# A change to a kernel

A Trainium2 kernel in Tile. Each change is traced through the code before it is run; then its result is given, and at the end why.

## The inputs

From the reference program:

~~~python
D_MODEL = 1024
BATCH = 1
SEQ = 256
DEPTH = 2
GRID_W = 64
CTX_LEN = 256
N_MIXERS = 2
NORM_EPS = 1e-6
RW_HEAD = 64
RW_HEADS = D_MODEL // RW_HEAD
DECAY_LORA = 64
AAA_LORA = 64
GATE_LORA = 128
LNX_EPS = 64e-5
DA_HEADS = 8
DA_HEAD = D_MODEL // (2 * DA_HEADS)
QBLOCK = 128
ROPE_BASE = 10000.0
ROPE_FREQS = DA_HEAD // 4
N_GROUPS = 4
EXPERTS_PER_GROUP = 8
TOP_K_IN_GROUP = 2
D_EXPERT = D_MODEL // 4
kernel_name = 'hybrid_rwkv7_diffattn_hmoe_prefix_dit'
~~~

The reference program's inputs, by name, type and shape:

~~~text
x: float32 [1, 256, 1024]
c: float32 [1, 1024]
ctx: float32 [1, 256, 1024]
c_ctx: float32 [1024]
norm1_g: float32 [2, 1024]
norm2_g: float32 [2, 1024]
w_mod: float32 [2, 1024, 6144]
b_mod: float32 [2, 6144]
rw_mu: float32 [1, 6, 1024]
rw_w_rkv: float32 [1, 3, 1024, 1024]
rw_w0: float32 [1, 2, 1024]
rw_w1: float32 [1, 2, 1024, 64]
rw_w2: float32 [1, 2, 64, 1024]
rw_a0: float32 [1, 2, 1024]
rw_a1: float32 [1, 2, 1024, 64]
rw_a2: float32 [1, 2, 64, 1024]
rw_g1: float32 [1, 1024, 128]
rw_g2: float32 [1, 128, 1024]
rw_k_k: float32 [1, 1024]
rw_k_a: float32 [1, 1024]
rw_r_k: float32 [1, 16, 64]
rw_lnx_g: float32 [1, 1024]
rw_lnx_b: float32 [1, 1024]
rw_w_o: float32 [1, 1024, 1024]
da_w_qkv: float32 [1, 1024, 3072]
da_q_norm_g: float32 [1, 64]
da_k_norm_g: float32 [1, 64]
da_lam_q1: float32 [1, 64]
da_lam_k1: float32 [1, 64]
da_lam_q2: float32 [1, 64]
da_lam_k2: float32 [1, 64]
da_subln_g: float32 [1, 128]
da_w_o: float32 [1, 1024, 1024]
moe_router_g: float32 [2, 1024, 4]
moe_router_g_b: float32 [2, 4]
moe_router_e: float32 [2, 4, 1024, 8]
moe_router_e_b: float32 [2, 4, 8]
moe_w_gate: float32 [2, 4, 8, 1024, 256]
moe_w_up: float32 [2, 4, 8, 1024, 256]
moe_w_down: float32 [2, 4, 8, 256, 1024]
~~~

## The kernel

This version passes the check below. Parts that the changes do not touch are left out, as marked.

~~~python
import math
from contextlib import ExitStack
import numpy as np
import concourse.bass as bass
import concourse.tile as tile
from concourse import mybir
F32 = mybir.dt.float32
F32R = mybir.dt.float32r
BF16 = mybir.dt.bfloat16
I32 = mybir.dt.int32
AF = mybir.ActivationFunctionType
OP = mybir.AluOpType
AX = mybir.AxisListType
PSUM = bass.MemoryType.PSUM
P = 128
# ... lines 16 to 19 left out
CH = 64
NCH = T // CH
# ... lines 22 to 25 left out
def _vec_layout():
    names = ["n1_0", "n2_0", "n1_1", "n2_1"] + [f"mu{j}" for j in range(6)]
    names += ["w0_0", "w0_1", "a0_0", "a0_1", "k_k", "k_a", "r_k", "lnx_g", "lnx_b"]
    for i, n in enumerate(names):
# ... lines 30 to 33 left out
def _cols(v):
    return np.asarray(v).reshape(KT, P).T
def _kpack(w):
    k, n = w.shape
    return w.reshape(k // P, P, n).transpose(1, 0, 2)
def pack(inp):
    g = {k: np.asarray(v) for k, v in inp.items()}
    a = {}
    xa = np.concatenate([g["ctx"][0], g["x"][0]], axis=0)
    a["xT"] = _kpack(xa.T)
    a["cT"] = np.stack([_cols(g["c_ctx"]), _cols(g["c"][0])], axis=2)
    vec = {
        "n1_0": g["norm1_g"][0], "n2_0": g["norm2_g"][0], "n1_1": g["norm1_g"][1], "n2_1": g["norm2_g"][1],
        "w0_0": g["rw_w0"][0, 0], "w0_1": g["rw_w0"][0, 1], "a0_0": g["rw_a0"][0, 0], "a0_1": g["rw_a0"][0, 1],
        "k_k": g["rw_k_k"][0], "k_a": g["rw_k_a"][0], "r_k": g["rw_r_k"][0].reshape(-1),
# ... lines 49 to 52 left out
    a["vecs"] = np.concatenate([_cols(vec[n]) for n in _VEC_NAMES], axis=1)
    a["bmod"] = np.stack([g["b_mod"][i].reshape(48, P).T for i in range(2)], axis=1)
    a["wmod"] = g["w_mod"].reshape(2, KT, P, 3, 2048).transpose(0, 3, 1, 2, 4)
    w1 = g["rw_w1"][0].transpose(1, 0, 2).reshape(D, P)
    a1 = g["rw_a1"][0].transpose(1, 0, 2).reshape(D, P)
    a["lora1"] = np.stack([_kpack(w1), _kpack(a1), _kpack(g["rw_g1"][0])], axis=1)
    a["lora2"] = np.stack([g["rw_w2"][0].reshape(P, D), g["rw_a2"][0].reshape(P, D), g["rw_g2"][0]], axis=1)
    a["wrkv"] = g["rw_w_rkv"][0].reshape(3, KT, P, 4, 256).transpose(0, 3, 2, 1, 4)
    a["wo0"] = g["rw_w_o"][0].reshape(KT, P, 4, 256).transpose(2, 1, 0, 3)
    a["wqkv"] = g["da_w_qkv"][0].reshape(KT, P, 12, 256).transpose(2, 1, 0, 3)
    a["wo1"] = g["da_w_o"][0].reshape(KT, P, 4, 256).transpose(2, 1, 0, 3)
    a["dav"] = np.stack([np.tile(g["da_q_norm_g"][0], 2), np.tile(g["da_k_norm_g"][0], 2), g["da_subln_g"][0]], axis=1)
    a["dal"] = np.stack([g["da_lam_q1"][0], g["da_lam_q2"][0], g["da_lam_k1"][0], g["da_lam_k2"][0]], axis=1)
    a["rope"] = _rope()
    for i in range(2):
        rt = np.concatenate([g["moe_router_g"][i], g["moe_router_e"][i].transpose(1, 0, 2).reshape(D, 32)], axis=1)
        rb = np.concatenate([g["moe_router_g_b"][i], g["moe_router_e_b"][i].reshape(32)])
        a[f"wrt{i}"] = _kpack(rt)
        a[f"brt{i}"] = np.broadcast_to(rb, (P, 36))
    gate = g["moe_w_gate"].reshape(2, 32, KT, P, 256)
    up = g["moe_w_up"].reshape(2, 32, KT, P, 256)
    gu = np.concatenate([gate, up], axis=4).transpose(0, 1, 3, 2, 4).reshape(2, 32, P, KT * 512)
    dn = g["moe_w_down"].reshape(2, 32, 2, P, D).transpose(0, 1, 3, 2, 4).reshape(2, 32, P, 2 * D)
    a["wexp"] = np.concatenate([gu, dn], axis=3)
    a["consts"], a["consts2"] = _consts()
    return {k: np.ascontiguousarray(v) for k, v in a.items()}
def _rope():
    row = np.repeat(np.arange(NC_ // 64), 64)
    col = np.tile(np.arange(64), NC_ // 64)
    inv = np.float32(10000.0) ** (-np.arange(16, dtype=np.float32) / np.float32(16))
    ang = np.stack([row, col], -1).astype(np.float32)[:, :, None] * inv
    cos, sin = np.cos(ang), np.sin(ang)
    C = np.ones((P, T), np.float32)
    S = np.zeros((P, T), np.float32)
    sw = np.zeros((P, P), np.float32)
    for r in range(P):
# ... lines 89 to 91 left out
        S[r, NC_:] = sin[:, ax, f] * (-1 if hf == 0 else 1)
        sw[r ^ 16, r] = 1
    return np.concatenate([C, S, sw], axis=1)
CST = {}
SCAN_CST = ("mup", "id2", "mgk0", "mgk1", "qm", "eye", "smask")
def _consts():
    i = np.arange(P)
    c = {}
    c["ident"] = np.eye(P)
    c["ones"] = np.ones((P, P))
    c["blk"] = (i[:, None] // 64 == i[None, :] // 64).astype(np.float64)
    sel = np.zeros((P, 8))
# ... lines 104 to 107 left out
    r64 = i % 64
    col = np.arange(64)
    up = (col[None, :] > r64[:, None])
    upi = (col[None, :] >= r64[:, None])
    lo = (col[None, :] < r64[:, None])
    loi = (col[None, :] <= r64[:, None])
    c["mup"] = up
    c["id2"] = (col[None, :] == r64[:, None])
    c["mgk0"] = np.concatenate([up, upi], 1)
    c["mgk1"] = np.concatenate([lo, loi], 1)
# ... lines 118 to 127 stand in the diff
    c["r4"] = np.broadcast_to(4.0 - np.arange(4), (P, 4))
    c["r8"] = np.broadcast_to(8.0 - np.arange(8), (P, 8))
    c["iota"] = np.broadcast_to(np.arange(128.0), (P, 128))
    c["thr"] = np.broadcast_to(np.arange(1, 8) * 64.0, (P, 7))
    c["er"] = np.broadcast_to(np.arange(32.0), (P, 32))
    c["pidx"] = i[:, None]
    c["e64"] = np.broadcast_to(np.arange(32.0) * 64, (P, 32))
    c["tri"] = (i[:, None] < i[None, :])
    parts = []
    for which in range(2):
        off = 0
        out = []
        for n, v in c.items():
# ... lines 141 to 145 left out
            out.append(v)
        parts.append(np.concatenate(out, 1))
    return parts
_consts()
class Prog:
# ... lines 151 to 157 left out
    def cst(self, n):
        i, o, w = CST[n]
        return (self.consts, self.consts2)[i][:, o:o + w]
# ... lines 161 to 165 left out
    def gemv_steps(self, layer, b, wpool, pspool, spool, tags=(("gv_ps", 1), ("gv_pm", 1)), wb=2, cut=1,
                   rtag="gv_rows"):
        nc = self.nc
        ps = pspool.tile([P, 512], F32, name="gv_ps", tag=tags[0][0], bufs=tags[0][1])
        n = 4 // cut
        for k in range(KT):
            for u in range(cut):
                w = wpool.tile([P, 512 * n], F32, name="wmod", tag="wmod", bufs=wb)
                nc.sync.dma_start(w, self.A["wmod"][layer, b, k, :, u * 512 * n:(u + 1) * 512 * n])
                for g in range(n):
                    gq = u * n + g
                    nc.tensor.matmul(ps[32 * gq:32 * gq + 32, :], self.cst_c[:, k, :], w[:, g * 512:(g + 1) * 512],
                                     start=(k == 0), stop=(k == 7))
                yield
        rows = spool.tile([P, 512], F32, name="gv_rows", tag=rtag, bufs=1)
        nc.scalar.copy(rows, ps)
        yield
        pm = pspool.tile([P, 4, 4, 2], F32, name="gv_pm", tag=tags[1][0], bufs=tags[1][1])
        for s in range(4):
            nc.tensor.matmul(pm[:, s].rearrange("p g r -> p (g r)"), rows[:, s * P:(s + 1) * P],
                             self.cst("sel"), start=True, stop=True)
# ... lines 187 to 191 left out
    def build(self):
        tc, nc, A = self.tc, self.nc, self.A
        with ExitStack() as es:
# ... lines 195 to 217 left out
            for i, n in enumerate(["w0_0", "w0_1", "a0_0", "a0_1"]):
# ... lines 219 to 244 left out
    def rstd(self, ss_ps, pool, n, width, eps_col, tag):
        nc = self.nc
        sd = pool.tile([P, width], F32, name=tag + "_sd", tag=tag + "_sd", bufs=1)
        nc.scalar.activation(sd, ss_ps, AF.Sqrt, bias=self.epsc[:, eps_col:eps_col + 1], scale=1.0 / n)
# ... lines 249 to 251 left out
    def rwkv(self):
        tc, nc, A = self.tc, self.nc, self.A
        with ExitStack() as es:
# ... lines 255 to 257 left out
            self.id2 = self.cst("id2")
# ... lines 259 to 272 left out
            xp = self.es.enter_context(tc.tile_pool(name="xp", bufs=1, side="right"))
            self.X1 = xp.tile([P, KT, T], F32, name="X1")
            self.H2 = xp.tile([P, KT, T], F32, name="H2")
            segs = ((0, slice(0, NC_)), (1, slice(NC_, T)))
# ... lines 277 to 282 left out
    def rwkv_features(self):
        tc, nc, A = self.tc, self.nc, self.A
        RS, wh, ah, gh, l2 = self.rw
        with ExitStack() as es:
# ... lines 287 to 289 left out
            pp = es.enter_context(tc.tile_pool(name="f_ps", bufs=2, space=PSUM))
# ... lines 291 to 293 left out
            for k in range(KT):
                sq = sp.tile([P, T], F32, name="sq", tag="sq")
                nc.scalar.activation(sq, xT[:, k, :], AF.Square)
                nc.tensor.matmul(ss, self.cst("ones"), sq, start=(k == 0), stop=(k == 7))
            rs = self.rstd(ss, mp, D, T, 0, "n1")
            with tc.tile_pool(name="f_wm", bufs=4) as wm:
# ... lines 300 to 311 left out
            for k in range(KT):
                t = sp.tile([P, T], F32, name="xn", tag="sq")
                nc.vector.tensor_tensor(t, xT[:, k, :], rs, OP.mult)
                for s in range(2):
                    nc.scalar.activation(H[:, k, s, 1:NC_ + 1], t[:, s * NC_:(s + 1) * NC_], AF.Identity,
                                         bias=sh[:, k, s:s + 1], scale=sc1[:, k, s:s + 1])
# ... lines 318 to 328 left out
            nc.scalar.copy(ah, lps[1])
            nc.scalar.activation(gh, lps[2], AF.Tanh, scale=0.5)
# ... lines 331 to 333 left out
            for j in (1, 0, 2):
# ... lines 335 to 340 left out
                for pq in range(4):
                    w = wp.tile([P, KT, 256], F32, name="wr", tag="wr", bufs=3)
                    nc.sync.dma_start(w, A["wrkv"][j, pq])
                    for h in range(2):
                        p = pq * 2 + h
                        ps = pp.tile([P, T], F32, name="prj", tag="prj", bufs=2)
                        for k in range(KT):
                            nc.tensor.matmul(ps, w[:, k, h * P:(h + 1) * P], mx[:, k, :], start=(k == 0),
                                             stop=(k == 7))
                        o = sp.tile([P, T], F32, name="rkv_o", tag="rkv_o", bufs=3)
                        nc.scalar.copy(o, ps)
                        nc.sync.dma_start(RS[p, :, j, :], o)
                        if j == 1:
                            sq = sp.tile([P, T], F32, name="ksq", tag="sq")
                            nc.scalar.activation(sq, ps, AF.Square, scale=self.vec("k_k", p))
                            s2 = pp.tile([P, T], F32, name="kss", tag="lora", bufs=3)
                            nc.tensor.matmul(s2, self.cst("blk"), sq, start=True, stop=True)
# ... lines 358 to 360 left out
                            nc.sync.dma_start(RS[p, :, 3, :], kk)
    def rwkv_scan(self):
        with self.tc.manual_schedule(engines={mybir.EngineType.PE}):
            self.rwkv_scan_body()
    def rwkv_scan_body(self):
        tc, nc, A = self.tc, self.nc, self.A
        RS, wh, ah, gh, l2 = self.rw
        order = [list(range(8)), [3, 2, 1, 0, 7, 6, 5, 4]]
        ident = self.cst("ident")
        HS = (slice(0, 64), slice(64, 128))
        with ExitStack() as es:
            sb = es.enter_context(tc.tile_pool(name="s_sb", bufs=1))
            ps = es.enter_context(tc.tile_pool(name="s_ps", bufs=1, space=PSUM))
            LXs = [sb.tile([P, 2, NCH, CH], F32, name=f"LX{i}") for i in range(2)]
            for lx in LXs:
                for h in range(2):
                    nc.gpsimd.memset(lx[64 * h + 32:64 * h + 64, 0, :, 0:32], 0.0)
                    nc.gpsimd.memset(lx[64 * h:64 * h + 32, 1, :, 32:64], 0.0)
            EPs = [sb.tile([P, 2, NCH, CH + 1], F32, name=f"EP{z}") for z in range(2)]
            for ep in EPs:
                nc.gpsimd.memset(ep[:, :, :, 0:1], 1.0)
            def pair(o, a, b, start, stop=True):
                for hs in HS:
                    nc.tensor.matmul(o[hs], a[hs], b[hs], start=start, stop=stop, skip_group_check=True)
            def c3(t):
                return t.rearrange("p (c t) -> p c t", t=CH)
            def feats(p, st):
                rk = sb.tile([P, 4, T], F32, name="rkvk", tag="rkvk", bufs=2)
                nc.sync.dma_start(rk, RS[p])
                F = sb.tile([P, 2, NCH, P], F32, name="F", tag="F", bufs=3)
                BKT = sb.tile([P, 2, NCH, P], F32, name="BKT", tag="BKT", bufs=2)
                E = sb.tile([P, 2, NCH], F32, name="E", tag="E", bufs=3)
                f2 = sb.tile([P, 2, T], F32, name="f2", tag="f2", bufs=1)
                st.update(V=rk[:, 2, :], F=F, BKT=BKT, E=E)
                for z in range(2):
                    zs = HS[z]
                    pw = ps.tile([P, T], F32, name="pw", tag="mm", bufs=1)
                    nc.tensor.matmul(pw, l2[zs, 0, p * P:(p + 1) * P], wh[zs, :], start=True, stop=True)
                    sw = sb.tile([P, T], F32, name="sw", tag="sw", bufs=1)
                    nc.scalar.activation(sw, pw, AF.Tanh, bias=self.hb[:, z, p:p + 1], scale=0.5)
                    nc.gpsimd.tensor_scalar(sw, sw, 0.5, 0.5, op0=OP.mult, op1=OP.add)
                    yield
                    pa = ps.tile([P, T], F32, name="pa", tag="mm", bufs=1)
                    nc.tensor.matmul(pa, l2[zs, 1, p * P:(p + 1) * P], ah[zs, :], start=True, stop=True)
                    at = sb.tile([P, T], F32, name="at", tag="at", bufs=1)
                    nc.scalar.activation(at, pa, AF.Tanh, bias=self.hb[:, 2 + z, p:p + 1], scale=0.5)
                    gs = sb.tile([P, T], F32, name="gs", tag="gs", bufs=1)
                    nc.vector.tensor_tensor_scan(gs, self.cst("smask"), sw, 0.0, OP.mult, OP.add)
                    yield
                    kd = f2[:, z, :]
                    nc.scalar.activation(kd, at, AF.Identity, bias=self.ka1[:, p:p + 1], scale=self.kah[:, p:p + 1])
                    nc.gpsimd.tensor_tensor(kd, kd, rk[:, 1, :], OP.mult)
                    nc.vector.scalar_tensor_tensor(at, at, 1.0, rk[:, 3, :], op0=OP.add, op1=OP.mult)
                    yield
                    ep, em = EPs[z][:, 0], EPs[z][:, 1]
                    nc.scalar.activation(em[:, :, 1:CH + 1], c3(gs), AF.Exp, scale=-DECAY)
                    nc.scalar.activation(ep[:, :, 1:CH + 1], c3(gs), AF.Exp, scale=DECAY)
                    nc.gpsimd.tensor_copy(E[:, z, :], em[:, :, CH])
                    xc, inc = slice(0, CH), slice(1, CH + 1)
                    er, ea, eb = (em[:, :, inc], em[:, :, xc], ep[:, :, inc]) if z == 0 else \
                        (ep[:, :, xc], ep[:, :, inc], em[:, :, xc])
                    yield
                    nc.vector.tensor_tensor(F[:, z, :, 0:64], c3(rk[:, 3, :]), ea, OP.mult)
                    nc.gpsimd.tensor_tensor(BKT[:, z, :, 64:128], c3(kd), eb, OP.mult)
                    yield
                    nc.vector.scalar_tensor_tensor(BKT[:, z, :, 0:64], c3(at), -0.5, eb, op0=OP.mult, op1=OP.mult)
                    yield
                    nc.vector.tensor_tensor(F[:, z, :, 64:128], c3(rk[:, 0, :]), er, OP.mult)
                    yield
                s = sb.tile([P, T], F32, name="bs", tag="gs", bufs=1)
                nc.gpsimd.tensor_tensor(s, f2[:, 0, :], f2[:, 1, :], OP.add)
                nc.vector.scalar_tensor_tensor(s, s, self.vec("r_k", p), rk[:, 0, :], op0=OP.mult, op1=OP.mult)
                yield
                pb = ps.tile([P, T], F32, name="pb", tag="mm", bufs=1)
                nc.tensor.matmul(pb, self.cst("blk"), s, start=True, stop=True)
                bv = sb.tile([P, T], F32, name="bv", tag="bv", bufs=3)
                nc.vector.tensor_tensor(bv, pb, rk[:, 2, :], OP.mult)
                st["bv"] = bv
                yield
            def gram_n(p, st):
                F, BKT = st["F"], st["BKT"]
                NN = sb.tile([P, 2, NCH, CH], F32, name="NN", tag="NN", bufs=1)
                st["NN"] = NN
                up = self.cst("mup")[:, None, :].to_broadcast([P, NCH, CH])
                for z in range(2):
                    g = ps.tile([P, NCH, CH], F32, name="gn", tag="g", bufs=3)
                    for c in range(NCH):
                        a, b = F[:, z, c, 0:64], BKT[:, z, c, 0:64]
                        if z == 0:
                            a, b = b, a
                        pair(g[:, c, :], a, b, True)
                        if c % 4 == 3:
                            yield
# ... lines 454 to 460 stand in the diff
                    if c == 3:
# ... lines 462 to 504 stand in the diff
                st["LX"] = LX
                n = NN.rearrange("p z c t -> p t (z c)")
# ... lines 507 to 513 stand in the diff
                    if q == 0:
                        nc.vector.tensor_scalar(L, W, qm[:, 0:1], None, op0=OP.mult)
# ... lines 516 to 522 stand in the diff
                    nc.vector.tensor_tensor(tv, L[:, s + 1:32, s:s + 1].to_broadcast([P, m, w]),
                                            X[:, s:s + 1, 0:w].to_broadcast([P, m, w]), OP.mult)
                    nc.vector.tensor_tensor(X[:, s + 1:32, 0:w], X[:, s + 1:32, 0:w], tv, OP.add)
                    yield
                DD = sb.tile([P, 2, T], F32, name="DD", tag="W", bufs=1)
                Dd = DD[:, 0, :].rearrange("p (c d q) -> p c d q", d=2, q=16)
                nc.vector.transpose(Dd.rearrange("p c d q -> p c (d q)"), X.rearrange("p t c -> p c t"))
                Dv = Dd.rearrange("p c d q -> p q (c d)")
                DT = DD[:, 1, :].rearrange("p (t c) -> p t c", c=32)
                nc.vector.transpose(DT, Dv)
                yield
                yield
                tp = ps.tile([P, 16, 32], F32, name="tl", tag="g", bufs=3)
                Q = [(slice(64 * h, 64 * h + 32), slice(64 * h + 32, 64 * h + 64)) for h in range(2)]
                for j in range(16):
                    z, c = j // 8, j % 8
                    for h, (q0, q1) in enumerate(Q):
                        nc.tensor.matmul(tp[q1, j, :], NN[q0, z, c, 32:64], Dv[q0, j, :], start=True, stop=True,
                                         tile_position=(64 * h, 64 * h + 32))
                    if j % 8 == 7:
                        yield
                TL = sb.tile([P, T], F32, name="TL", tag="X", bufs=1).rearrange("p (t c) -> p t c", c=32)
                for q0, q1 in Q:
                    nc.scalar.copy(TL[q1], tp[q1])
                yield
                for q0, q1 in Q:
                    nc.vector.tensor_copy(LX[q0, 0, :, 0:32], DT[q0, 0:8, :])
                    nc.vector.tensor_copy(LX[q1, 0, :, 32:64], DT[q1, 0:8, :])
                    nc.vector.tensor_copy(LX[q0, 1, :, 0:32], Dv[q0, 8:16, :])
                    nc.vector.tensor_copy(LX[q1, 1, :, 32:64], Dv[q1, 8:16, :])
                yield
                xp = ps.tile([P, 2, NCH, 32], F32, name="xp", tag="g", bufs=3)
                for c in range(NCH):
                    for h, (q0, q1) in enumerate(Q):
                        nc.tensor.matmul(xp[q0, 0, c, :], TL[q1, c, :], DT[q1, c, :], start=True, stop=True,
                                         tile_position=(64 * h + 32, 64 * h))
                        nc.tensor.matmul(xp[q1, 1, c, :], DT[q1, 8 + c, :], TL[q1, 8 + c, :], start=True, stop=True,
                                         tile_position=(64 * h + 32, 64 * h + 32))
                    if c == 3:
                        yield
                for q0, q1 in Q:
                    nc.scalar.copy(LX[q0, 0, :, 32:64], xp[q0, 0])
# ... lines 565 to 614 stand in the diff
            def finish(p, st):
                py = st["py"]
                y = sb.tile([P, T], F32, name="y", tag="y", bufs=1)
                nc.scalar.copy(y, py)
                if "y" in self.dbg:
                    nc.sync.dma_start(self.dbg["y"][:, p, :], y)
                yield
                pm = ps.tile([P, T], F32, name="pm", tag="mm", bufs=1)
                nc.tensor.matmul(pm, self.cst("blk"), y, start=True, stop=True)
                nc.vector.scalar_tensor_tensor(y, pm, -1.0 / 64, y, op0=OP.mult, op1=OP.add)
                yield
                sq = sb.tile([P, T], F32, name="ysq", tag="ysq", bufs=1)
                nc.scalar.activation(sq, y, AF.Square)
                yield
                pv = ps.tile([P, T], F32, name="pv", tag="mm", bufs=1)
                nc.tensor.matmul(pv, self.cst("blk"), sq, start=True, stop=True)
                nc.scalar.activation(sq, pv, AF.Ln, bias=self.epsc[:, 2:3], scale=1.0 / 64)
                nc.scalar.activation(sq, sq, AF.Exp, scale=-0.5)
                yield
                nc.vector.tensor_tensor(y, y, sq, OP.mult)
                yield
                nc.scalar.activation(y, y, AF.Identity, bias=self.vec("lnx_b", p), scale=self.vec("lnx_g", p))
                nc.gpsimd.tensor_tensor(y, y, st["bv"], OP.add)
                yield
                pg = ps.tile([P, T], F32, name="pg", tag="mm", bufs=1)
# ... lines 640 to 642 left out
                yield
            def gemv(bank):
                yield from self.gemv_steps(*bank, sb, ps, sb, (("gv", 1), ("mm", 1)), cut=2, rtag="ysq")
            def run(main, subs):
                subs = [[g, n, a, b, 0] for g, n, a, b in subs]
                i = 0
                for _ in main:
                    for s in subs:
# ... lines 651 to 656 left out
                for s in subs:
# ... lines 658 to 661 left out
            sts = [{} for _ in range(KT)]
            def before(i):
                yield from gram_n(i, sts[i])
                yield from solve(i, sts[i])
            for _ in feats(0, sts[0]):
                pass
            run(before(0), [(grams(0, sts[0]), 26, 0, 30), (feats(1, sts[1]), 16, 0, 40)])
            for i in range(KT):
                subs = []
                if i > 0:
                    subs.append((finish(i - 1, sts[i - 1]), 7, 0, 14))
                if i + 1 < KT:
                    subs.append((before(i + 1), 49, 0, 47))
                    subs.append((grams(i + 1, sts[i + 1]), 26, 2, 36))
                if i + 2 < KT:
                    subs.append((feats(i + 2, sts[i + 2]), 16, 8, 46))
                if i < len(banks):
                    subs.append((gemv(banks[i]), 17, 4, 44))
                run(chain(i, sts[i]), subs)
            for _ in finish(KT - 1, sts[KT - 1]):
                pass
    def out_proj(self, ztile, wname, layer, seg_cols, X1, H2, gname, TT, load_res):
        tc, nc, A = self.tc, self.nc, self.A
        sc = self.scale_cols(layer, gname, 4, f"sc2_{layer}")
        sh = self.modcols(layer, 3)
        m2 = self.modcols(layer, 2)
        with ExitStack() as es:
            wp = es.enter_context(tc.tile_pool(name="o_w", bufs=3))
            sp = es.enter_context(tc.tile_pool(name="o_s", bufs=2))
            pp = es.enter_context(tc.tile_pool(name="o_ps", bufs=2, space=PSUM))
# ... lines 692 to 694 left out
            for pq in range(4):
                w = wp.tile([P, KT, 256], F32, name="wo", tag="wo")
                nc.sync.dma_start(w, A[wname][pq])
                for h in range(2):
                    p = pq * 2 + h
                    ps = pp.tile([P, TT], F32, name="o_prj", tag="prj", bufs=2)
                    for k in range(KT):
                        nc.tensor.matmul(ps, w[:, k, h * P:(h + 1) * P], ztile[:, k, :], start=(k == 0),
                                         stop=(k == 7))
                    for s, cs in seg_cols:
                        nc.vector.scalar_tensor_tensor(X1[:, p, cs], ps[:, cs], m2[:, p, s:s + 1], X1[:, p, cs],
# ... lines 706 to 708 left out
                    nc.tensor.matmul(ss, self.cst("ones"), sq, start=(p == 0), stop=(p == 7))
            rs = self.rstd(ss, sp, D, TT, 0, "n2")
            for p in range(KT):
                nc.vector.tensor_tensor(H2[:, p, :], X1[:, p, :], rs, OP.mult)
                for s, cs in seg_cols:
                    nc.scalar.activation(H2[:, p, cs], H2[:, p, cs], AF.Identity, bias=sh[:, p, s:s + 1],
                                         scale=sc[:, p, s:s + 1])
    def attention(self):
        tc, nc, A = self.tc, self.nc, self.A
        X1, H2 = self.X1, self.H2
        ident = self.cst("ident")
        li = 0.8 - 0.6 * math.exp(-0.3)
        segs = ((0, slice(0, NC_)), (1, slice(NC_, T)))
        with ExitStack() as es:
            ap = es.enter_context(tc.tile_pool(name="a_p", bufs=1))
            Z1 = ap.tile([P, KT, NC_], F32, name="Z1")
            with ExitStack() as es2:
                pp = es2.enter_context(tc.tile_pool(name="a_ps", bufs=2, space=PSUM))
# ... lines 727 to 730 left out
                C, S, SW = rope[:, 0:T], rope[:, T:2 * T], rope[:, 2 * T:]
# ... lines 732 to 738 left out
                nc.tensor.matmul(lp, self.cst("ones")[0:64, :], pr, start=True, stop=True)
# ... lines 740 to 747 left out
                for k in range(KT):
                    sq = sp.tile([P, T], F32, name="a_sq", tag="sq")
                    nc.scalar.activation(sq, X1[:, k, :], AF.Square)
                    nc.tensor.matmul(ss, self.cst("ones"), sq, start=(k == 0), stop=(k == 7))
# ... lines 752 to 755 left out
                for k in range(KT):
                    nc.vector.tensor_tensor(H1[:, k, :], X1[:, k, :], rs, OP.mult)
                    for s, cs in segs:
                        nc.scalar.activation(H1[:, k, cs], H1[:, k, cs], AF.Identity, bias=sh[:, k, s:s + 1],
                                             scale=sc[:, k, s:s + 1])
# ... lines 761 to 764 left out
                def rnorm(ps_in, n, width, tag):
                    r = sp.tile([P, width], F32, name=tag, tag=tag)
                    nc.scalar.activation(r, ps_in, AF.Ln, bias=self.epsc[:, 0:1], scale=1.0 / n)
                    nc.scalar.activation(r, r, AF.Exp, scale=-0.5)
                    return r
                for which, dstT, n0 in ((1, Kt, 0), (0, Qt, NC_)):
                    w_ = T - n0
                    for pq in range(4):
                        w = wp.tile([P, KT, 256], F32, name="wq", tag="wq")
                        nc.sync.dma_start(w, A["wqkv"][which * 4 + pq])
                        for h in range(2):
                            p = pq * 2 + h
                            ps = pp.tile([P, w_], F32, name="a_prj", tag="prj", bufs=2)
                            for k in range(KT):
                                nc.tensor.matmul(ps, w[:, k, h * P:(h + 1) * P], H1[:, k, n0:T], start=(k == 0),
                                                 stop=(k == 7))
                            sq = sp.tile([P, w_], F32, name="q_sq", tag="sq")
                            nc.scalar.activation(sq, ps, AF.Square)
                            rw = sp.tile([P, w_], F32, name="q_raw", tag="q_raw")
                            nc.scalar.activation(rw, ps, AF.Copy, scale=dav[:, which:which + 1])
                            s2 = pp.tile([P, w_], F32, name="q_ss", tag="aux", bufs=2)
                            nc.tensor.matmul(s2, self.cst("blk"), sq, start=True, stop=True)
# ... lines 787 to 790 left out
                            nc.vector.tensor_tensor(t, sw, S[:, n0:T], OP.mult)
# ... lines 792 to 794 left out
                for pq in range(4):
                    w = wp.tile([P, KT, 256], F32, name="wq", tag="wq")
                    nc.sync.dma_start(w, A["wqkv"][8 + pq])
                    for i in range(4):
                        ps = pp.tile([P, 256], F32, name="v_prj", tag="prj", bufs=2)
                        for k in range(KT):
                            nc.tensor.matmul(ps, H1[:, k, i * P:(i + 1) * P], w[:, k, :], start=(k == 0), stop=(k == 7))
                        nc.scalar.copy(V1[:, i, pq * 256:(pq + 1) * 256], ps)
                for h in range(8):
                    AT = sp.tile([P, 4, 2, P], F32, name="AT", tag="AT")
                    for qt in range(2):
                        pe = []
                        zz = sp.tile([P, 2], F32, name="zz", tag="zz")
                        for m in range(2):
                            ms = slice(64 * m, 64 * m + 64)
# ... lines 810 to 812 left out
                            nc.vector.tensor_reduce(mx, scp, AX.X, OP.max)
                            nc.vector.tensor_scalar(mx, mx, -0.125, None, op0=OP.mult)
                            e = sp.tile([P, T], F32, name="pe", tag="pe", bufs=4)
                            nc.scalar.activation(e, scp, AF.Exp, bias=mx, scale=0.125, accum_out=zz[:, m:m + 1])
                            pe.append(e)
# ... lines 818 to 823 left out
                        for kt in range(4):
                            nc.tensor.transpose(tp[:, kt, :], pe[0][:, kt * P:(kt + 1) * P], ident)
                        nc.scalar.copy(AT[:, :, qt, :], tp)
# ... lines 827 to 833 left out
                    nc.tensor.matmul(s2, self.cst("ones"), sq, start=True, stop=True)
# ... lines 835 to 838 left out
            self.out_proj(Z1, "wo1", 1, ((1, slice(0, NC_)),), self.X1, self.H2, "n2_1", NC_, None)
            self.dump("x3", self.X1)
    def moe(self, layer, TT):
# ... lines 842 to 845 left out
        ident = self.cst("ident")
        with ExitStack() as es:
            mp = es.enter_context(tc.tile_pool(name=f"m{layer}", bufs=1))
            wp = es.enter_context(tc.tile_pool(name=f"m{layer}w", bufs=3))
            pp = es.enter_context(tc.tile_pool(name=f"m{layer}p", bufs=1, space=PSUM))
# ... lines 851 to 866 left out
            nc.vector.tensor_tensor(lg, lp, brt[:, None, :].to_broadcast([P, NT, 36]), OP.add)
# ... lines 868 to 870 left out
            def bc(t, n):
                return t[:, :, None].to_broadcast([P, NT, n])
            def first_max(vals, mx, rc, n, name):
                eq = st(name + "q", NT, n)
                nc.vector.tensor_tensor(eq, vals, bc(mx, n), OP.is_ge)
                nc.vector.tensor_tensor(eq, eq, self.cst(rc)[:, None, :].to_broadcast([P, NT, n]), OP.mult)
                m = st(name + "m", NT)
                nc.vector.tensor_reduce(m, eq, AX.X, OP.max)
# ... lines 879 to 883 left out
            nc.vector.tensor_reduce(gm, gl, AX.X, OP.max)
# ... lines 885 to 889 left out
            nc.vector.tensor_reduce(gz, ge, AX.X, OP.add)
            te = st("te", NT, 4, 8)
            nc.vector.tensor_tensor(te, lg[:, :, 4:36].rearrange("p n (g e) -> p n g e", e=8),
                                    ohg[:, :, :, None].to_broadcast([P, NT, 4, 8]), OP.mult)
            el = st("el", NT, 8)
            nc.vector.tensor_reduce(el, te.rearrange("p n g e -> p n e g"), AX.X, OP.add)
            m1 = st("m1", NT)
            nc.vector.tensor_reduce(m1, el, AX.X, OP.max)
# ... lines 898 to 901 left out
            nc.vector.tensor_reduce(m2, el2, AX.X, OP.max)
# ... lines 903 to 913 left out
            for j, oh in enumerate((oh1, oh2)):
                m = st(f"M{j}", NT, 4, 8)
                nc.vector.tensor_tensor(m, ohg[:, :, :, None].to_broadcast([P, NT, 4, 8]),
                                        oh[:, :, None, :].to_broadcast([P, NT, 4, 8]), OP.mult)
                Ms.append(m.rearrange("p n g e -> p n (g e)"))
# ... lines 919 to 926 left out
            for i in range(NT):
                for j in range(i + 1):
                    nc.tensor.matmul(rp[:, i, :], self.cst("tri" if j == i else "ones"), M[:, j, :], start=(j == 0),
                                     stop=(j == i))
            rank = st("rank", NT, 32)
            nc.scalar.copy(rank, rp)
# ... lines 933 to 937 left out
            for i in range(NT):
                nc.tensor.matmul(cp_, self.cst("ones"), M[:, i, :], start=(i == 0), stop=(i == NT - 1))
# ... lines 940 to 942 left out
            nc.vector.tensor_tensor(B, cnt[:, :, None].to_broadcast([P, 32, NI]),
                                    self.cst("thr")[:, None, 0:NI].to_broadcast([P, 32, NI]), OP.is_gt)
# ... lines 945 to 1004 left out
            xp = es.enter_context(tc.tile_pool(name=f"m{layer}x", bufs=1, side="right"))
# ... lines 1006 to 1150 left out
~~~

## The check

Each version is built for the chip and then run in the instruction-level simulator with its race detector on. The run must end, and the outputs must be finite and agree with the reference within bounds. A version can fail by a data race, a semaphore race, a deadlock, NaN or inf, wrong values, a read of memory that it has not written, or a refusal by the build. The simulator fills memory that was never written with NaN and refuses most reads of bytes that still belong to an earlier tile. Tile gives a tile its slot at its first write; tiles of one tag take their slots in the order in which the code first writes them, while other ready work may be reordered; a deadlock over slots is found when the kernel is built. The race detector takes semaphore waits and drains, with what follows from them, as order. Queue order serves between TensorE's matmuls and transposes, except in the row-tile case below; on another engine it does not order a compute instruction's write after an earlier compute instruction's read, whatever the distance. It also counts as data races, when nothing orders them, two engines on one PSUM bank and 32-partition quadrant, reads included; two matmuls from different row tiles of one tiling mode into one bank and quadrant; and two Pool instructions in which different Q7 cores both read or both write the same 16 partitions, the cores being counted from each operand's start partition. A wait on an engine's compute instruction covers its earlier compute instructions. Most reads of SBUF or PSUM bytes last written under another tensor's name are refused, padding included.

## Change 1, to the kernel above

~~~diff
--- before.py
+++ after.py
@@ -118,10 +118,7 @@
     q = (i // 32) % 2
     c["qm"] = np.stack([q == 0, q == 1], 1)
     dup = (i % 32) // 16
-    eye = np.zeros((P, 32, 16))
-    for t in range(32):
-        eye[dup == t % 2, t, t // 2] = 1
-    c["eye"] = eye.reshape(P, 512)
+    c["eye"] = np.repeat(np.stack([dup == 0, dup == 1], 1), 16, axis=1)
     sm = np.ones((P, T))
     sm[:, ::CH] = 0
     c["smask"] = sm
@@ -454,7 +451,8 @@
                     nc.vector.tensor_tensor(NN[:, z], g, up, OP.mult)
             def grams(p, st):
                 F, BKT, V = st["F"], st["BKT"], st["V"]
-                VT = sb.tile([P, NCH, CH], F32, name="VT", tag="VT", bufs=2)
+                VT = sb.tile([P, NCH, CH], F32, name="VT", tag="VT", bufs=1)
+                UV = sb.tile([P, 2, NCH, 2, CH], F32, name="UV", tag="UV", bufs=2)
                 vt = ps.tile([P, NCH, CH], F32, name="vt", tag="g", bufs=3)
                 for c in range(NCH):
                     pair(vt[:, c, :], V[:, c * CH:(c + 1) * CH], self.id2, True)
@@ -462,43 +460,51 @@
                         yield
                 nc.scalar.copy(VT, vt)
                 yield
-                GK = sb.tile([P, 2, NCH, P], F32, name="GK", tag="GK", bufs=2)
-                AB = sb.tile([P, 2, NCH, CH], F32, name="AB", tag="AB", bufs=2)
+                vt2 = ps.tile([P, NCH, CH], F32, name="vt2", tag="g", bufs=3)
+                for c in range(NCH):
+                    nc.tensor.matmul(vt2[64:128, c, :], V[0:64, c * CH:(c + 1) * CH], self.id2[0:64], start=True, stop=True)
+                for z in range(2):
+                    nc.scalar.copy(UV[64:128, z, :, 1, :], vt[64:128])
+                yield
+                for z in range(2):
+                    nc.scalar.copy(UV[64:128, z, :, 0, :], vt2[64:128])
+                AR = sb.tile([P, 2, NCH, 2, CH], F32, name="AR", tag="AR", bufs=2)
                 BK = sb.tile([P, 2, NCH, P], F32, name="BK", tag="BK", bufs=2)
                 AV = sb.tile([P, 2, NCH, CH], F32, name="AV", tag="AV", bufs=2)
+                st.update(UV=UV, AR=AR, BK=BK, AV=AV)
                 for z in range(2):
-                    mk = self.cst(f"mgk{z}")[:, None, :].to_broadcast([P, 4, P])
-                    for cg in range(2):
-                        c4 = slice(cg * 4, cg * 4 + 4)
-                        g = ps.tile([P, 4, P], F32, name="gk", tag="g", bufs=3)
-                        for ci in range(4):
-                            pair(g[:, ci, :], BKT[:, z, cg * 4 + ci, 64:128], F[:, z, cg * 4 + ci, :], True)
-                            if ci % 2:
-                                yield
-                        nc.vector.tensor_tensor(GK[:, z, c4, :], g, mk, OP.mult)
+                    AK = sb.tile([P, NCH, CH], F32, name="AK", tag="AK", bufs=1)
+                    mk, mr = (self.cst(f"mgk{z}")[:, None, o:o + CH].to_broadcast([P, NCH, CH]) for o in (0, CH))
+                    g = ps.tile([P, NCH, CH], F32, name="ak", tag="g", bufs=3)
+                    for c in range(NCH):
+                        pair(g[:, c, :], BKT[:, z, c, 64:128], F[:, z, c, 0:64], True)
+                        if c % 4 == 3:
+                            yield
+                    nc.vector.tensor_tensor(AK, g, mk, OP.mult)
                     for cg in range(2):
                         c4 = slice(cg * 4, cg * 4 + 4)
                         g = ps.tile([P, 4, P], F32, name="tp", tag="g", bufs=3)
                         for ci in range(4):
-                            for q in range(2):
-                                pair(g[:, ci, HS[q]], BKT[:, z, cg * 4 + ci, HS[q]], self.id2, True)
+                            nc.tensor.matmul(g[:, ci, :], BKT[:, z, cg * 4 + ci, :], ident, start=True, stop=True)
                             if ci % 2:
                                 yield
                         nc.scalar.copy(BK[:, z, c4, :], g)
+                        g = ps.tile([P, 4, 2, CH], F32, name="ar", tag="g", bufs=3)
+                        for ci in range(4):
+                            c = cg * 4 + ci
+                            for h in range(2):
+                                nc.tensor.matmul(g[:, ci, h, :], BKT[HS[h], z, c, :], F[HS[h], z, c, 64:128], start=True,
+                                                 stop=True)
+                            if ci % 2:
+                                yield
+                        nc.vector.tensor_tensor(AR[:, z, c4].rearrange("p c h t -> p (c h) t"),
+                                                g.rearrange("p c h t -> p (c h) t"), mr, OP.mult)
                     g = ps.tile([P, NCH, CH], F32, name="av", tag="g", bufs=3)
                     for c in range(NCH):
-                        pair(g[:, c, :], GK[:, z, c, 0:64], VT[:, c, :], True)
+                        pair(g[:, c, :], AK[:, c, :], VT[:, c, :], True)
                         if c % 4 == 3:
                             yield
                     nc.scalar.copy(AV[:, z], g)
-                    g = ps.tile([P, NCH, CH], F32, name="ab", tag="g", bufs=3)
-                    for c in range(NCH):
-                        pair(g[:, c, :], BKT[:, z, c, 0:64], F[:, z, c, 64:128], True)
-                        if c % 4 == 3:
-                            yield
-                    nc.vector.tensor_tensor(AB[:, z], g, self.cst(f"mgk{z}")[:, None, 64:128].to_broadcast(
-                        [P, NCH, CH]), OP.mult)
-                st.update(VT=VT, GK=GK, AB=AB, BK=BK, AV=AV)
             def solve(p, st):
                 NN = st["NN"]
                 LX = LXs[p % 2]
@@ -507,7 +513,10 @@
                 L = sb.tile([P, 2, T], F32, name="L", tag="L", bufs=1).rearrange("p a (b c) -> p (a b) c", c=32)
                 qm = self.cst("qm")
                 X = sb.tile([P, T], F32, name="X", tag="X", bufs=1).rearrange("p (t c) -> p t c", c=16)
-                nc.gpsimd.tensor_copy(X.rearrange("p t c -> p (t c)"), self.cst("eye"))
+                Xf = X.rearrange("p t c -> p (t c)")
+                nc.gpsimd.memset(Xf, 0.0)
+                for d in range(2):
+                    nc.gpsimd.tensor_copy(Xf[:, 16 * d::33], self.cst("eye")[:, 16 * d:16 * d + 16])
                 for q in range(2):
                     W = sb.tile([P, 2, T], F32, name="W", tag="W", bufs=1).rearrange("p a (b c) -> p (a b) c", c=32)
                     nc.vector.transpose(W, n[:, 32 * q:32 * q + 32, None, :].to_broadcast([P, 32, 2, 16]))
@@ -516,7 +525,7 @@
                     else:
                         nc.vector.scalar_tensor_tensor(L, W, qm[:, 1:2], L, op0=OP.mult, op1=OP.add)
                     yield
-                tmp = sb.tile([P, 256], F32, name="xt", tag="xt", bufs=1)
+                tmp = sb.tile([P, 144], F32, name="xt", tag="xt", bufs=1)
                 for s in range(31):
                     m, w = 31 - s, s // 2 + 1
                     tv = tmp[:, 0:m * w].rearrange("p (m w) -> p m w", w=w)
@@ -565,50 +574,53 @@
                     nc.scalar.copy(LX[q1, 1, :, 0:32], xp[q1, 1])
                 yield
             def chain(p, st):
-                F, VT, GK, AB, BK, AV, LX, E = (st[n] for n in ("F", "VT", "GK", "AB", "BK", "AV", "LX", "E"))
-                SU = sb.tile([P, 2, NCH, 2, CH], F32, name="SU", tag="SU", bufs=1)
+                F, UV, AR, BK, AV, LX, E = (st[n] for n in ("F", "UV", "AR", "BK", "AV", "LX", "E"))
+                S = sb.tile([P, 2, NCH, CH], F32, name="S", tag="S", bufs=1)
                 py = ps.tile([P, T], F32, name="py", tag="py", bufs=1)
                 st["py"] = py
                 nc.vector.memset(py, 0.0)
                 def ys(i, z):
                     c = order[z][i]
                     o = py[:, c * CH:(c + 1) * CH]
-                    pair(o, VT[:, c, :], GK[:, z, c, 64:128], False, False)
                     if i > 0:
-                        pair(o, SU[:, z, c, 0, :], F[:, z, c, 64:128], False, False)
-                    pair(o, SU[:, z, c, 1, :], AB[:, z, c, :], False, False)
+                        pair(o, S[:, z, c, :], F[:, z, c, 64:128], False, False)
+                    for h in range(2):
+                        nc.tensor.matmul(o[HS[h]], UV[:, z, c, h, :], AR[:, z, c, h, :], start=False, stop=False,
+                                         skip_group_check=True)
                 pcs, bss = [None, None], [None, None]
                 for i in range(8):
                     for z in range(2):
                         c = order[z][i]
-                        pc = ps.tile([P, 3, CH], F32, name=f"pc{z}", tag=f"pc{z}", bufs=1)
+                        pc = ps.tile([P, 4, CH], F32, name=f"pc{z}", tag=f"pc{z}", bufs=1)
                         pcs[z] = pc
                         if i > 0:
-                            pair(pc[:, 0, :], F[:, z, c, 0:64], SU[:, z, c, 0, :], True)
+                            pair(pc[:, 0, :], F[:, z, c, 0:64], S[:, z, c, :], True, False)
                             bs = sb.tile([P, CH], F32, name="bs", tag=f"Bs{z}", bufs=2)
                             nc.vector.tensor_tensor(bs, pc[:, 0, :], AV[:, z, c, :], OP.add)
+                            if i < 7:
+                                pair(pc[:, 3, :], self.id2, S[:, z, c, :], False, False)
                         else:
                             bs = AV[:, z, c, :]
                         bss[z] = bs
-                        if i < 7:
-                            pair(pc[:, 2, :], BK[:, z, c, 64:128], VT[:, c, :], i == 0, False)
-                            if i > 0:
-                                pair(pc[:, 2, :], self.id2, SU[:, z, c, 0, :], False, False)
                         yield
                     for z in range(2):
                         c = order[z][i]
-                        pair(pcs[z][:, 1, :], LX[:, z, c, :], bss[z], False)
-                        nc.scalar.copy(SU[:, z, c, 1, :], pcs[z][:, 1, :])
+                        for h in range(2):
+                            nc.tensor.matmul(pcs[z][0:64, 1 + h, :], LX[HS[h], z, c, :], bss[z][HS[h]], start=(i == 0),
+                                             stop=False, skip_group_check=True)
+                        nc.scalar.copy(UV[0:64, z, c], pcs[z][0:64, 1:3, :])
                         if i > 0:
                             ys(i - 1, z)
                         yield
                     for z in range(2):
                         c = order[z][i]
                         if i < 7:
-                            pair(pcs[z][:, 2, :], BK[:, z, c, 0:64], SU[:, z, c, 1, :], False)
+                            for h in range(2):
+                                nc.tensor.matmul(pcs[z][HS[h], 3, :], BK[:, z, c, HS[h]], UV[:, z, c, h, :], start=(i == 0),
+                                                 stop=True, skip_group_check=True)
                             cn = order[z][i + 1]
                             ce = c if z == 0 else cn
-                            nc.scalar.activation(SU[:, z, cn, 0, :], pcs[z][:, 2, :], AF.Copy, scale=E[:, z, ce:ce + 1])
+                            nc.scalar.activation(S[:, z, cn, :], pcs[z][:, 3, :], AF.Copy, scale=E[:, z, ce:ce + 1])
                         yield
                 for z in range(2):
                     ys(7, z)
~~~

### Trace

1. The diff, hunk by hunk.
- Hunk 1: constant `eye` shrinks from [128,512] to [128,32].
- Hunk 2: `VT` goes to bufs=1; new SBUF tile `UV` [128,2,8,2,64], bufs=2.
- Hunk 3: new PSUM tile `vt2` (tag `g`) and four ScalarE copies into `UV[64:128]`. `GK` and `AB` are replaced by `AK` and `AR`. `BK` is built with full `ident` matmuls. New PSUM tile `ar` [128,4,2,64] on tag `g`.
- Hunk 4: `X` is built by a Pool memset and two strided Pool copies.
- Hunk 5: `xt` shrinks from 256 to 144 columns.
- Hunk 6: `SU` becomes `S`; `pc` grows to [128,4,64]; the matmuls of `chain` and `ys` are rewired through `UV`, `AR` and `BK`.

2. Hunks 1 and 4. The old `eye` has a 1 at flat index t*16 + t//2 where dup == t%2. For t=2j this is 33j; for t=2j+1 it is 33j+16. The new copy writes `Xf[:, 16*d::33]`. With d=0 the indices are 0..495, 16 elements. With d=1 they are 16..511, also 16 elements. The source `eye[:, 16d:16d+16]` holds dup==d, so the values equal the old ones. All operands start at partition 0, so each Q7 core keeps its own 16 partitions. The memset and the copies hit one tile, and Tile orders them.

3. Hunk 5. Does `tmp[:, 0:m * w]` fit 144 columns, with m=31-s and w=s//2+1?
- s=0 gives 31.
- s=12 gives 19*7=133.
- s=14 gives 17*8=136.
- s=16 gives 15*9=135.
- s=30 gives 16.
The maximum is 136, below 144.

4. `vt2` and `UV`. `matmul(vt2[64:128, c, :], V[0:64, ...], self.id2[0:64])` has K=64 at row 0 and its output at partition 64. All eight matmuls use the same row tile. The copies write `UV[64:128, z, :, 1, :]` from `vt[64:128]` and `UV[64:128, z, :, 0, :]` from `vt2[64:128]`, for both z. That covers partitions 64..127 whole. `vt2[0:64]` is never written and never read.
Partitions 0..63 of `UV` come from `nc.scalar.copy(UV[0:64, z, c], pcs[z][0:64, 1:3, :])` at trip i. The state matmul reads them later in the same trip. `ys(i-1, z)` reads the chunk of the previous trip. Each read has its writer ahead of it.

5. Slot pressure on tag `g`, bufs=3. `vt` now lives until the `UV` copies. These are written in the same generator step as the `vt2` matmuls. The copies out of `vt2` follow one yield later. Meanwhile `before` holds at most one `g` tile across a yield (`gn`, `tl` or `xp`). Between the `VT` copy and `vt2`, one further allocation can fall, so three slots suffice in the printed flow. The interleaving in `run` (lines 651 to 656) is left out, so the exact order is not traced.
`VT` with bufs=1 is last read by the `av` matmuls inside `grams`, ahead of the next `grams` in program order.

6. `AK` and `BK`. `mk` is `mgk{z}[:, 0:64]` and `mr` is `[:, 64:128]`, each broadcast to [128,8,64]. The `ak` tile uses `pair`: the first matmul reads rows 0..63 and writes partitions 0..63, the second reads rows 64..127 and writes partitions 64..127. The row tiles differ, but so do the quadrants (0-1 against 2-3), which closes that pair.
The `tp` tile takes `matmul(g[:, ci, :], BKT[:, z, c, :], ident)` with K=128, one row tile, 4*128 = 512 fp32, exactly one bank.

7. The `ar` tile. `ps.tile([P, 4, 2, CH])` holds 4*2*64*4 = 2048 bytes per partition, one bank. The loop for z=0, cg=0, ci=0 runs as follows.
- h=0: `matmul(g[:, 0, 0, :], BKT[0:64, 0, 0, :], F[0:64, 0, 0, 64:128])`. K=64, operands at partition 0, M=128, output partitions 0..127, columns 0..63.
- h=1: `matmul(g[:, 0, 1, :], BKT[64:128, 0, 0, :], F[64:128, 0, 0, 64:128])`. K=64, operands at partition 64, M=128, output partitions 0..127, columns 64..127.
The Trainium skill, "TensorE: Matmul & The Clock Gate", states that the row tile follows the partition where the operands start. These are therefore row tiles 0 and 64 of one 64x128 tiling mode.
Both write the same bank in all four quadrants, back to back on the PE queue. Does anything order them? The columns are disjoint. The inputs `BKT` and `F` were complete earlier, so no wait falls between them. Tile gives two TensorE writes queue order only, and the check says queue order does not serve across row tiles. The Trainium skill, "PSUM — Partial Sum Buffer", states that different row tiles cannot access one bank at the same time and that such writes into one bank and quadrant collide. The pattern repeats for ci=1..3, both cg and both z. It is first issued in `grams(0, ...)`, inside the first `run`. This is a PSUM bank conflict that the detector counts on every schedule.

8. How does the unchanged code avoid this? In `solve`, `xp[q0, 0]` and `xp[q1, 1]` both read operands from q1, so they share a row tile. `tp[q1]` for h=0 and h=1 lands in quadrants 1 and 3. Every `pair` keeps its two row tiles in separate quadrants. No printed line of the old code puts two row tiles into one quadrant, so the finding of step 7 is new to this change.

9. `chain`, briefly. `matmul(pcs[z][0:64, 1 + h, :], LX[HS[h], ...], bss[z][HS[h]])` has h=0 at row tile 0 and h=1 at row tile 64. Both write partitions 0..63 of the same `pc` bank, one directly after the other. At i=0 `bss` is `AV`, ready in advance, so no wait separates them. This is a second conflict of the same kind, met later than step 7.
On the written-bits: at i=0 all matmuls start, and each region is written once. At i>0 `pair(pc[:, 0, :], ..., True, False)` clears the bank bits in all quadrants. Slots 1 and 2 then overwrite, and slot 3 takes the `id2` product before `BK` adds to it. The `ys` and state matmuls with K=128 use a single row tile. `pc` is 1024 bytes and stays within one bank.

10. Space, per partition.
- Old: `VT` 4096, `GK` 16384, `AB` 8192, `SU` 8192, `xt` 1024, `eye` 2048; total 39936 bytes.
- New: `VT` 2048, `UV` 16384, `AR` 16384, `AK` 2048, `S` 4096, `xt` 576, `eye` 128; total 41664 bytes.
Growth is 1728 bytes. The full total cannot be formed from the printed lines. The PSUM tags and bank count are unchanged.

11. Weighing. The constant, the `xt` size, the `UV` coverage and the accumulation bits all close. A refusal by the build or a slot deadlock is not shown by any printed line. The certain fault met first is the pair of `ar` matmuls from row tiles 0 and 64 into one bank and the same quadrants, in `grams(0)`. The `pc` pair in `chain` comes second. The run is expected to stop with a data race on PSUM.

Verdict before the run: it fails with a data race (chance of passing: 6 in 100).

### Result

The version failed with a data race.

~~~text
PsumBankConflict: PSUM bank conflict (core 0): PE WRITE(ar_1002) and the earlier PE WRITE(ar_1002) both use PSUM bank 1, partitions 0-31, and nothing orders them: the earlier instruction is PE instruction #352 and engine PE is only synchronized with PE instructions through #331. PSUM collision: two Tensor Engine matmuls from different row tiles (stationary operands at SBUF partitions 0 and 64, tiling mode 64x128) write the same PSUM bank quadrant (partitions 0-127 and 0-127) without ordering. The PE array runs different row tiles of one tiling mode concurrently; on trn2 this is NRT error 1004 (PSUM_COLLISION) at 4 or more fp32 columns per matmul and silently wrong sums at 1-2 columns.
Prior Instruction I-1003 :  PE Matmult wait:S[Activation_49]>=87 out=[dt.float32@ar_1002_set:[[512, 128], [1, 64]]] in=[dt.float32@F_810_set+64:[[2048, 64], [1, 64]], dt.float32@BKT_811_set:[[2048, 64], [1, 128]]] start_tensor_calc=True stop_tensor_calc=True tile_size=(64, 128) tile_position=(0, 0) 
Current Instruction I-1004 :  PE Matmult out=[dt.float32@ar_1002_set+64:[[512, 128], [1, 64]]] in=[dt.float32@F_810_set+131136:[[2048, 64], [1, 64]], dt.float32@BKT_811_set+131072:[[2048, 64], [1, 128]]] start_tensor_calc=True stop_tensor_calc=True tile_size=(64, 128) tile_position=(64, 0) 
~~~

## Trying a fix

Step 7 found this fault: I-1003 (stationary `BKT` at partition 0) and I-1004 (at 64) are the `h` pair of `ar_1002`, both in bank 1, all quadrants. A repair must give each row tile its own bank. Step 9's `pc` pair needs one K=128 row tile; `id2` at row 0 also races its `h=1`.

~~~diff
--- before.py
+++ after.py
@@ -377,4 +377,7 @@
             for ep in EPs:
                 nc.gpsimd.memset(ep[:, :, :, 0:1], 1.0)
+            BDs = [sb.tile([P, 2, CH], F32, name=f"BD{z}") for z in range(2)]
+            for bd in BDs:
+                nc.gpsimd.memset(bd, 0.0)
             def pair(o, a, b, start, stop=True):
                 for hs in HS:
@@ -490,14 +493,12 @@
                                 yield
                         nc.scalar.copy(BK[:, z, c4, :], g)
-                        g = ps.tile([P, 4, 2, CH], F32, name="ar", tag="g", bufs=3)
-                        for ci in range(4):
-                            c = cg * 4 + ci
-                            for h in range(2):
-                                nc.tensor.matmul(g[:, ci, h, :], BKT[HS[h], z, c, :], F[HS[h], z, c, 64:128], start=True,
-                                                 stop=True)
-                            if ci % 2:
+                    for h in range(2):
+                        g = ps.tile([P, NCH, CH], F32, name="ar", tag="g", bufs=3)
+                        for c in range(NCH):
+                            nc.tensor.matmul(g[:, c, :], BKT[HS[h], z, c, :], F[HS[h], z, c, 64:128], start=True,
+                                             stop=True)
+                            if c % 4 == 3:
                                 yield
-                        nc.vector.tensor_tensor(AR[:, z, c4].rearrange("p c h t -> p (c h) t"),
-                                                g.rearrange("p c h t -> p (c h) t"), mr, OP.mult)
+                        nc.vector.tensor_tensor(AR[:, z, :, h, :], g, mr, OP.mult)
                     g = ps.tile([P, NCH, CH], F32, name="av", tag="g", bufs=3)
                     for c in range(NCH):
@@ -588,5 +589,5 @@
                         nc.tensor.matmul(o[HS[h]], UV[:, z, c, h, :], AR[:, z, c, h, :], start=False, stop=False,
                                          skip_group_check=True)
-                pcs, bss = [None, None], [None, None]
+                pcs = [None, None]
                 for i in range(8):
                     for z in range(2):
@@ -596,17 +597,16 @@
                         if i > 0:
                             pair(pc[:, 0, :], F[:, z, c, 0:64], S[:, z, c, :], True, False)
-                            bs = sb.tile([P, CH], F32, name="bs", tag=f"Bs{z}", bufs=2)
-                            nc.vector.tensor_tensor(bs, pc[:, 0, :], AV[:, z, c, :], OP.add)
+                            for h in range(2):
+                                nc.vector.tensor_tensor(BDs[z][HS[h], h, :], pc[HS[h], 0, :], AV[HS[h], z, c, :], OP.add)
                             if i < 7:
                                 pair(pc[:, 3, :], self.id2, S[:, z, c, :], False, False)
                         else:
-                            bs = AV[:, z, c, :]
-                        bss[z] = bs
+                            for h in range(2):
+                                nc.vector.tensor_copy(BDs[z][HS[h], h, :], AV[HS[h], z, c, :])
                         yield
                     for z in range(2):
                         c = order[z][i]
-                        for h in range(2):
-                            nc.tensor.matmul(pcs[z][0:64, 1 + h, :], LX[HS[h], z, c, :], bss[z][HS[h]], start=(i == 0),
-                                             stop=False, skip_group_check=True)
+                        nc.tensor.matmul(pcs[z][0:64, 1:3, :], LX[:, z, c, :], BDs[z], start=(i == 0), stop=False,
+                                         skip_group_check=True)
                         nc.scalar.copy(UV[0:64, z, c], pcs[z][0:64, 1:3, :])
                         if i > 0:
~~~

Each `ar` tile now takes one row tile, and a reused `g` bank waits for its readers. The zero off-diagonal blocks of `BDs` let one K=128 matmul give both heads' U without mixing. The yield count of `grams` stays the same, and `BDs` takes the 1024 bytes that the `Bs` tags held. The change's own growth of 1728 bytes and the left-out parts of `run` remain the risks; both look smaller than the chance of a pass. Chance of passing: 77 in 100.

The patched version passed the check.

The pass confirms the two edits together; neither was run alone, and the patched version was not run on a chip. It cures the fault: no bank and quadrant is left to two unordered row tiles of one tiling mode. "must give each row tile its own bank" and "needs one K=128 row tile" say too much: order, or separate quadrants, would also do. The patch gives up the two buffers of `bs` and adds `BDs` copies at i=0.

## Why change 1 failed

The rule that decides the case comes from the message and from the Trainium skill, "PSUM — Partial Sum Buffer": two row tiles of one tiling mode must not write one bank and quadrant unordered, whatever their columns. That page reports error 1004 at four or more fp32 columns; these matmuls write 64, so a chip is harmed too. Before the change `AB` and `GK` were built with `pair`, which kept its two row tiles in separate quadrants.

The trace in hindsight. The forecast of the trace was right, and step 7 decided it. Step 2 holds on recount: 32j+j = 33j and 32j+16+j = 33j+16. Step 8 says too much in "No printed line of the old code puts two row tiles into one quadrant": in `feats`, `pw` and `pa` take their operands at partition 0 for z=0 and at partition 64 for z=1, and all write 128 partitions of the single `mm` slot. They are separate tiles, each written only after the earlier tile's reader is done, so the conclusion of the step stands. Step 5 rested on the left-out lines of `run`, step 10 on an unformed space total; the run reached the simulator, so the build found neither a slot deadlock nor a lack of space. The second fault of step 9 was never reported by a run, and the patched version no longer has its two row tiles.

To carry over. When a change adds matmuls whose operands start at different partitions, such as 0 and 64, list the bank and output quadrants of each. Disjoint columns of one PSUM bank do not keep two row tiles of one tiling mode apart when their output partitions share a quadrant.
